# A change to a kernel

A Trainium2 kernel in raw Bass. Each change is traced through the code before it is run; then its result is given, and at the end why.

## The inputs

From the reference program:

~~~python
D_MODEL = 1024
BATCH = 1
SEQ = 512
DEPTH = 1
CHUNK = 64
Q_BLOCK = 128
N_MEM = 256
MIX_WIDTH = D_MODEL
FOX_WIDTH = MIX_WIDTH // 2
HGRN_WIDTH = MIX_WIDTH - FOX_WIDTH
FOX_HEAD_DIM = 64
FOX_HEADS = FOX_WIDTH // FOX_HEAD_DIM
HGRN_KEY_DIM = 128
HGRN_HEADS = HGRN_WIDTH // HGRN_KEY_DIM
HGRN_VAL_DIM = HGRN_WIDTH // HGRN_HEADS
X_HEADS = 4
X_HEAD_DIM = D_MODEL // X_HEADS
D_FF = 4 * D_MODEL
EPS = 1e-6
SPLITS = (FOX_WIDTH, FOX_WIDTH, FOX_WIDTH, FOX_HEADS, HGRN_WIDTH, HGRN_WIDTH, HGRN_WIDTH, HGRN_WIDTH)
IN_COLS = sum(SPLITS)
DEPTH_2 = 2
GRID_W = 64
POOL_WINDOWS = (2, 4, 8, 16)
N_POOL_GROUPS = 4
POOL_GROUP_DIM = D_MODEL // 8
POOL_DIM = N_POOL_GROUPS * POOL_GROUP_DIM
ATT_HEADS = 8
ATT_KV_HEADS = 2
ATT_HEAD_DIM = D_MODEL // 16
ATT_Q_DIM = ATT_HEADS * ATT_HEAD_DIM
ATT_KV_DIM = ATT_KV_HEADS * ATT_HEAD_DIM
ROPE_THETA = 10000.0
EVEN_IN_DIM = POOL_DIM + ATT_Q_DIM + 2 * ATT_KV_DIM
EVEN_MIX_DIM = POOL_DIM + ATT_Q_DIM
MLSTM_HEADS = 8
CONV_K = 5
def setup_inputs(seed=0):
    out = dict(first_inputs(seed))
    for name, value in second_inputs(seed + 1).items():
        if name != "x":
            out[name + "_2"] = value
    return out
def setup_inputs(seed=0):
    import zlib
    import numpy as np
    out = dict(_drawn_inputs(seed))
    spreads = {}
    factors = {'norm_mix_g': 3.332,
     'hgrn_lb_logits': 8.0,
     'hgrn_norm_g': 6.187,
     'norm_x_g': 8.0,
     'norm_mem_g': 8.0,
     'norm_ff_g': 2.985,
     'ev_b_pool_2': 6.106,
     'ev_q_gain_2': 8.0,
     'ev_k_gain_2': 8.0,
     'od_conv_b_2': 25.502}
    for name, (base, spread) in spreads.items():
        noise = np.random.default_rng([zlib.crc32(name.encode()), seed]).standard_normal(out[name].shape)
        drawn = base * np.exp(spread * noise) if base else spread * noise
        out[name] = __import__('jax').numpy.asarray(drawn.astype(out[name].dtype))
    for name, factor in factors.items():
        out[name] = (out[name] * factor).astype(out[name].dtype)
    return out
~~~

## The kernel

This version passes the check below. Parts that the changes do not touch are left out, as marked.

~~~python
from contextlib import ExitStack
import numpy as np
import concourse.bass as bass
from concourse import mybir
F32 = mybir.dt.float32
F32R = mybir.dt.float32r
BF16 = mybir.dt.bfloat16
U32 = mybir.dt.uint32
ALU = mybir.AluOpType
ACT = mybir.ActivationFunctionType
AX = mybir.AxisListType.X
P = 128
D = 1024
S = 512
KC = D // P
TB = S // P
# ... lines 17 to 21 left out
FOX_H, FOX_D = 8, 64
# ... lines 23 to 25 left out
GA_H = 8
# ... lines 27 to 37 left out
    def add(w, k0, kc, c0, cols, blocks=2):
# ... lines 39 to 43 left out
    for c0 in (0, 256, 512, 768):
        add("w_in", 0, KC, c0, UC)
    add("w_in", 0, KC, 1536, P, 1)
    for c0 in (1024, 1280, 2056, 2312, 1544, 1800, 3080, 3336, 2568, 2824):
        add("w_in", 0, KC, c0, UC)
    stage("out")
    for c0 in range(0, D, UC):
        add("w_out", 0, KC, c0, UC)
    stage("xkv")
    for c0 in range(0, 2 * D, UC):
        add("w_xkv", 0, KC, c0, UC)
    stage("xq")
    for c0 in range(0, D, UC):
        add("w_xq", 0, KC, c0, UC)
    stage("xo")
    for c0 in range(0, D, UC):
# ... lines 60 to 62 left out
        for c0 in range(g * D, (g + 1) * D, UC):
            add("w1", 0, KC, c0, UC)
        for c0 in range(0, D, UC):
            add("w2", g * KC, KC, c0, UC)
    stage("ev_in")
    for c0 in (1024, 512, 768, 0, 256):
        add("ev_w_in_2", 0, KC, c0, UC)
    stage("ev_out")
    for c0 in range(0, D, UC):
# ... lines 72 to 92 left out
UNITS, AT = plan()
N_UNITS = len(UNITS)
BLOCK0 = [sum(u[5] for u in UNITS[:n]) for n in range(N_UNITS + 1)]
BY_ACT = [u[0].startswith("ffn_w1") for u in UNITS for _ in range(u[5])]
TAKEN = [sum(not x for x in BY_ACT[:b]) for b in range(len(BY_ACT) + 1)]
SILUS = [sum(x for x in BY_ACT[:b]) for b in range(len(BY_ACT) + 1)]
FOX_UNIT = 7
FOX_FILL = (BLOCK0[FOX_UNIT], BLOCK0[AT["out"][0]])
# ... lines 101 to 106 stand in the diff
    if FOX_FILL[0] <= b < FOX_FILL[1]:
        return 2 + b % 2
    return 4 + b % 2 if V_FILL[0] <= b < V_FILL[1] else b % 4
def last_in_bank(b):
    return b - 2 if FOX_FILL[0] <= b < FOX_FILL[1] or V_FILL[0] + 2 <= b < V_FILL[1] else b - 4
Q0 = {}
_q = 0
for _name, _count in (("mix_norm", 8), ("mix", 8), ("mem", 8), ("x_norm", 8), ("x_att", 8), ("ff1_norm", 8),
                      ("ff1_u", 32), ("ev_norm", 8), ("ev_mix", 8), ("ff2_0_norm", 8), ("ff2_0_u", 22),
                      ("od_norm", 8), ("od_mix", 8), ("ff2_1_norm", 8), ("ff2_1_u", 22)):
    Q0[_name] = _q
    _q += _count
ATT = {
    "fox": dict(heads=FOX_H, step0=0, pv0=0, pvh=1, q0=Q0["mix"], col0=0),
# ... lines 121 to 126 left out
PR_RING = 4
# ... lines 128 to 152 left out
def bass_block_pair(nc, a, out):
    BASE = 16512
    top = [0]
    def place(name, shape, dt, offset=None):
        size = int(np.prod(shape[1:])) * (2 if dt == BF16 else 4)
        if offset is None:
            offset = top[0]
            top[0] += -(-size // 32) * 32
        return nc.alloc_sbuf_tensor_at(name, shape, dt, offset=BASE + offset), offset
# ... lines 162 to 165 left out
    hnH, HN = place("hnH", [P, KC, S], F32R)
    hnL = place("hnL", [P, KC, S], F32R)[0]
    uH, UHOFF = place("uH", [P, KC, S], F32R)
    uL, ULOFF = place("uL", [P, KC, S], F32R)
# ... lines 170 to 182 left out
    R, ROFF = [], []
# ... lines 184 to 194 left out
    AR = top[0]
    assert BASE + AR + 57600 <= 229344, AR
    ident = cst[:, C_IDENT, :]
    ones = cst[:, C_ONES, :]
    eps = small[:, 0:1]
    nmax = small[:, 4:8]
# ... lines 201 to 210 left out
    hstat = small[:, 72:104]
    hrs = small[:, 104:136]
    nmraw = small[:, 136:140]
# ... lines 214 to 224 left out
    vrow = place("vrow", [P, P], F32, AR + 16384)[0]
    brow = place("brow", [P, P], F32, AR + 16896)[0]
    fv = place("fv", [P, TB, 512], F32, AR + 16384)[0]
    gq = place("gq", [P, HG_H, S], F32, AR + 24576)[0]
# ... lines 229 to 235 stand in the diff
    qe = [place(f"qe{o}", [P, S], F32R, AR + 2048 * o)[0] for o in range(4)]
    qd = [place(f"qd{o}", [P, S], F32R, AR + 8192 + 2048 * o)[0] for o in range(4)]
    ke = [place(f"ke{o}", [P, S], F32R, UHOFF + 2048 * o)[0] for o in range(4)]
    kdd = [place(f"kdd{o}", [P, S], F32R, SQOFF[0] if o == 3 else ULOFF + 2048 * o)[0] for o in range(4)]
# ... lines 240 to 243 left out
    frow = [place(f"frow{i}", [FOX_H, S], F32, o)[0] for i, o in enumerate((ROFF[1], ROFF[0], TOFF[1]))]
# ... lines 245 to 248 left out
    dd = [place(f"dd{i}", [P, 8, S], F32, HN + 16384 * i)[0] for i in range(2)]
# ... lines 250 to 255 left out
    lnH = [place(f"lnH{i}", [P, TB, P], F32R, o)[0] for i, o in enumerate((ROFF[0], SSOFF))]
    lnL = [place(f"lnL{i}", [P, TB, P], F32R, o)[0] for i, o in enumerate((ROFF[1], GSOFF))]
# ... lines 258 to 264 left out
    xq = place("xq", [P, KC, S], F32, AR + 32768)[0]
    mdump = place("mdump", [P, D], F32, HN)[0]
    xdump = place("xdump", [P, D], F32, AR + 20480)[0]
    mT = [place(f"mT{i}", [P, M_MEM], F32, ROFF[i])[0] for i in range(2)]
    adaw = [place(f"adaw{i}", [P, KC, UC], F32, AR + 8192 * i)[0] for i in range(ADA_RING)]
# ... lines 270 to 276 stand in the diff
    gqe = [place(f"gqe{o}", [P, S], F32R, UHOFF + 8192 + 2048 * o)[0] for o in range(4)]
    gqd = [place(f"gqd{o}", [P, S], F32R, ULOFF + 8192 + 2048 * o)[0] for o in range(4)]
    cosb = place("cosb", [P, S], F32, AR + 25088)[0]
    sinb = place("sinb", [P, S], F32, AR + 27136)[0]
    icnt = place("icnt", [P, 4, S], F32, AR + 29184)[0]
# ... lines 282 to 315 left out
    with ExitStack() as ctx:
        ps = [ctx.enter_context(nc.psum_tensor(f"ps{i}", [P, S], F32)) for i in range(8)]
        def sem(name):
            return ctx.enter_context(nc.semaphore(name))
# ... lines 320 to 322 left out
        blk_taken = sem("blk_taken")
        op_t, op_hi, op_lo = sem("op_t"), sem("op_hi"), sem("op_lo")
        sq_done, sq_added, sum_done, root_done, inv_done, bc_done = (
            sem("sq_done"), sem("sq_added"), sem("sum_done"), sem("root_done"), sem("inv_done"), sem("bc_done"))
        cst_in, csts_in, x_in, vec_in, vec_tr, vec_cols = sem("cst_in"), sem("csts_in"), [sem(f"x_in{i}") for i in range(TB)], sem("vec_in"), sem("vec_tr"), sem("vec_cols")
        x_tr, x_cols, x_last = sem("x_tr"), sem("x_cols"), sem("x_last")
        setup, setup_d = sem("setup"), sem("setup_d")
        dstep = sem("dstep")
        astep = sem("astep")
        gstep = sem("gstep")
        sc_done, mx_done, ex_done, pn_done, tp_done, pt_done, pv_done = (
            sem("sc_done"), sem("mx_done"), sem("ex_done"), sem("pn_done"), sem("tp_done"), sem("pt_done"), sem("pv_done"))
        f_hi = sem("f_hi")
        f_l, f_rows, f_out, f_bc = sem("f_l"), sem("f_rows"), sem("f_out"), [sem(f"f_bc{i}") for i in range(2)]
        lvl_in = sem("lvl_in")
        h_act, h_fk, h_ln = sem("h_act"), sem("h_fk"), sem("h_ln")
        h_in, h_cast, h_lt, h_lh, h_ll, h_x = sem("h_in"), sem("h_cast"), sem("h_lt"), sem("h_lh"), sem("h_ll"), sem("h_x")
        h_e, h_q, h_k, h_pl, h_at = sem("h_e"), sem("h_q"), sem("h_k"), sem("h_pl"), sem("h_at")
        h_qb, h_kd, h_kt, h_kts, h_sp, h_st, h_o, h_os = (
            sem("h_qb"), sem("h_kd"), sem("h_kt"), sem("h_kts"), sem("h_sp"), sem("h_st"), sem("h_o"), sem("h_os"))
        h_sq, h_sum, h_rs, h_inv, h_bc = sem("h_sq"), sem("h_sum"), sem("h_rs"), sem("h_inv"), sem("h_bc")
        mem_in, m_root, m_n, m_tr, m_t = sem("mem_in"), sem("m_root"), sem("m_n"), sem("m_tr"), sem("m_t")
        ada_in = [sem(f"ada_in{i}") for i in range(ADA_RING)]
        ada_step = sem("ada_step")
        ada_acc, ada_mm, mod_done = sem("ada_acc"), sem("ada_mm"), sem("mod_done")
        relu_done, silu_done = sem("relu_done"), sem("silu_done")
        e_ms, e_root, e_inv = sem("e_ms"), sem("e_root"), sem("e_inv")
        e_bc = sem("e_bc")
        v_tr, v_row = sem("v_tr"), sem("v_row")
        ev_in, g_sq, g_sum, g_rs, g_n, g_rot, g_roped, g_dup, g_kd = (
# ... lines 353 to 358 stand in the diff
        mrow_out, bc_in = sem("mrow_out"), [sem(f"bc_in{i}") for i in range(BC_RING)]
        l_qk, l_w, l_a, l_wm, l_o, l_h = sem("l_qk"), sem("l_w"), sem("l_a"), sem("l_wm"), sem("l_o"), sem("l_h")
        n_sq, n_sum, n_rs, n_inv, n_h, n_tr, n_g = (
            sem("n_sq"), sem("n_sum"), sem("n_rs"), sem("n_inv"), sem("n_h"), sem("n_tr"), sem("n_g"))
        o_tr, o_cp, o_out = sem("o_tr"), sem("o_cp"), sem("o_out")
# ... lines 364 to 474 left out
        def _(pool):
            def low(n, value=None):
                _, _, kc, _, c, _ = UNITS[n]
                pool.wait_ge(w_hi, (n if value is None else value) + 1)
                for k0, k1 in ((0, kc // 2), (kc // 2, kc)):
                    nc.gpsimd.tensor_tensor(wL[n % 2][:, k0:k1, 0:c], raw[n % 2][:, k0:k1, 0:c],
                                            wH[n % 2][:, k0:k1, 0:c].bitcast(F32), ALU.subtract).then_inc(w_lo, 1)
            def lows(first, last):
                for n in range(first, last):
                    low(n)
# ... lines 485 to 500 left out
            lows(AT["out"][0] + 2, AT["ff1"][0])
# ... lines 502 to 504 left out
                    if u == 1:
                        second_low("ff1", n0 + u, i * 8 + (n0 + u))
                    else:
                        low(n0 + u, i * 8 + (n0 + u))
# ... lines 509 to 519 stand in the diff
                    n_out = S + 16 - 2 * half + 1
                    if g:
                        pool.wait_ge(gstep, g)
                    dst = pw[lev % 2]
                    nc.gpsimd.tensor_tensor(dst[:, 0:n_out], src[:, 0:n_out], src[:, half:half + n_out], ALU.add).then_inc(gstep, 1)
                    g += 1
                    src, half = dst[:], 2 * half
                off = 8 - w // 2
                pool.wait_ge(gstep, g)
                nc.gpsimd.tensor_tensor(pd[:, grp, :], src[:, off:off + S], icnt[:, grp, :], ALU.mult).then_inc(gstep, 1)
# ... lines 530 to 535 stand in the diff
                    for u in range(12):
                        if u == 1:
                            second_low(f"ff2_{layer}", n0 + u, i * 12 + (n0 + u))
                        else:
                            low(n0 + u, i * 12 + (n0 + u))
                lows(n0 + 24, n0 + 34)
            lows(AT["ev_out"][0] + 1, AT["ff2_0"][0])
# ... lines 543 to 546 left out
            lows(n + 2, n + 11)
# ... lines 548 to 576 left out
        def _(act):
            acts = [0]
            def chain(ins):
                acts[0] += 1
                ins.then_inc(astep, 1)
                act.wait_ge(astep, acts[0])
# ... lines 583 to 628 left out
            def attention(kind, beside={}):
                c = ATT[kind]
                ns = c["heads"] * TB
                width = {"cross": M_MEM, "grid": S}[kind]
                late = 3 if kind == "grid" else 0
                for s in range(ns + 7 + late):
                    g = c["step0"] + s
                    if s < ns:
                        i = s % TB
                        act.wait_ge(mx_done, g + 1)
                        act.wait_ge(tp_done, g - PR_RING + 1)
                        m = g % PR_RING
                        nc.scalar.activation(pr[m][:, 0:width], ps[4 + g % 2][:, 0:width], ACT.Exp, bias=nmax[:, m:m + 1],
                                             accum_out=rsum[:, m:m + 1]).then_inc(ex_done, 1)
                    t = s - 3
                    if 0 <= t < ns:
                        h, i = t // TB, t % TB
                        nj = width // P
                        act.wait_ge(tp_done, c["step0"] + t + 1)
                        if i == 0 and h >= 2:
                            act.wait_ge(pv_done, c["pv0"] + c["pvh"] * (h - 1))
                        nc.scalar.activation(pT[h % 2][:, 0:nj, i * P:(i + 1) * P],
                                             ps[6 + (c["step0"] + t) % 2][:, 0:nj * P].rearrange("p (j t) -> p j t", j=nj),
                                             ACT.Copy).then_inc(pt_done, 1)
                    if s in beside:
                        beside[s]()
# ... lines 655 to 660 stand in the diff
            def fox_attention():
                ns = FOX_H * TB
                for s in range(ns + 7):
                    if s < ns:
                        m, w = s % PR_RING, (s % TB + 1) * P
                        act.wait_ge(mx_done, s + 1)
                        nc.scalar.activation(fpr[m][:, 0:w], fpr[m][:, 0:w], ACT.Exp, bias=nmax[:, m:m + 1],
                                             accum_out=rsum[:, m:m + 1]).then_inc(ex_done, 1)
                    t = s - 3
                    if 0 <= t < ns:
                        w = (t % TB + 1) * P
                        act.wait_ge(tp_done, t + 1)
                        if t % TB == 0 and t >= 2 * TB:
                            act.wait_ge(pv_done, t // TB - 1)
                        nc.scalar.activation(probs(t // TB, t % TB), ps[6 + t % 2][:, 0:w].rearrange("p (b t) -> p b t", t=P),
                                             ACT.Copy).then_inc(pt_done, 1)
                    if s % TB == 1 and s // TB < FOX_H:
                        high(FOX_UNIT + 1 + s // TB)
                    if s == 10:
                        act.wait_ge(blk_taken, TAKEN[FOX_FILL[0] + 4])
# ... lines 681 to 837 left out
            n0, b0, q0 = AT["ff1"][0], AT["ff1"][1], Q0["ff1_u"]
# ... lines 839 to 868 left out
            def head_norm_roots(ps_):
# ... lines 870 to 872 left out
                for p in ps_:
                    nc.scalar.activation(gs[:, HEAD_ORDER[p], :], gs[:, HEAD_ORDER[p], :], ACT.Exp, scale=-0.5).then_inc(g_rs, 1)
# ... lines 875 to 887 left out
            def queries_high(o):
                act.wait_ge(g_roped, o + 2)
                nc.scalar.activation(gqe[o][0:64, :], evq[0:64, o, :], ACT.Copy)
                nc.scalar.activation(gqd[o][64:128, :], evq[64:128, o, :], ACT.Copy).then_inc(g_qh, 1)
            queries_high(0)
            for j in range(2):
                act.wait_ge(g_dup, j + 1)
                nc.scalar.activation(kdH[:, j, :], ps[DUP_BANK[j]][:], ACT.Copy).then_inc(g_kd, 1)
            queries_high(1)
# ... lines 897 to 903 stand in the diff
                n0, b0 = AT[name]
                q0 = Q0[name + "_u"]
                t0, s0 = TAKEN[b0], SILUS[b0]
                def pair(p, i=None):
                    last = 0 if i is not None else 1
                    n, b = n0 + 24 * last + 2 * p, b0 + 48 * last + 4 * p
                    taken = None if i is None else i * 16
                    for c in range(2):
                        act.wait_ge(blk_done, add(None if i is None else i * 24, b + c + 1))
                        act.wait_ge(blk_taken, add(taken, TAKEN[b] - 1 + c))
                        nc.scalar.activation(R[c][:], ps[(b + c) % 4][:], ACT.Silu).then_inc(silu_done, 1)
                    high(n + 2, i, 12, 24)
                    for c in range(2):
                        act.wait_ge(blk_taken, add(taken, TAKEN[b + 2 + c + 1]))
                        nc.scalar.activation(uH[:, 2 * p + c, :], T[(q0 + c) % 2][:], ACT.Copy).then_inc(op_hi, 1)
# ... lines 919 to 985 left out
            for h in range(ML_H):
                for d in range(2):
# ... lines 988 to 991 left out
                    for j in range(TB):
                        lo, hi = (j * P, S) if d == 0 else (0, (j + 1) * P)
                        row = h + 32 * d
                        nc.scalar.activation(wt[s % 4][j][:], bcr[s % BC_RING][:, lo:hi], ACT.Exp,
                                             bias=ccol[:, j, row:row + 1]).then_inc(l_w, 1)
# ... lines 997 to 1018 left out
        def _(dve):
            steps = [0]
            def chain(ins):
                steps[0] += 1
                ins.then_inc(dstep, 1)
                dve.wait_ge(dstep, steps[0])
# ... lines 1025 to 1059 left out
            def low_op(q, dstL, src, dstH, bias=None):
                dve.wait_ge(op_hi, q + 1)
                if bias is None:
                    nc.vector.tensor_tensor(dstL, src, dstH.bitcast(F32), ALU.subtract).then_inc(op_lo, 1)
                else:
                    nc.vector.scalar_tensor_tensor(out=dstL, in0=src, scalar=bias, in1=dstH.bitcast(F32),
                                                   op0=ALU.add, op1=ALU.subtract).then_inc(op_lo, 1)
# ... lines 1067 to 1094 left out
            def residual(b, j, gate=None, value=None):
                dve.wait_ge(blk_done, (b if value is None else value) + 1)
                if gate is None:
                    nc.vector.tensor_tensor(xT[:, j, :], ps[b % 4][:], xT[:, j, :], ALU.add).then_inc(blk_taken, 1)
                else:
                    nc.vector.scalar_tensor_tensor(out=xT[:, j, :], in0=ps[b % 4][:], scalar=gate(j), in1=xT[:, j, :],
                                                   op0=ALU.mult, op1=ALU.add).then_inc(blk_taken, 1)
            def attention(kind, beside={}):
                c = ATT[kind]
                ns = c["heads"] * TB
                width = {"cross": M_MEM, "grid": S}[kind]
                late = 3 if kind == "grid" else 0
                for s in range(ns + 8 + late):
                    g = c["step0"] + s
                    if s < ns:
                        h, i = s // TB, s % TB
                        m = g % PR_RING
                        dve.wait_ge(sc_done, g + 1)
                        chain(nc.vector.tensor_reduce(nmraw[:, m:m + 1], ps[4 + g % 2][:, 0:width], AX, ALU.max))
                        nc.vector.tensor_scalar(nmax[:, m:m + 1], nmraw[:, m:m + 1], -1.0, None, ALU.mult).then_inc(mx_done, 1)
                    if 1 <= s <= ns:
                        m = (g - 1) % PR_RING
                        dve.wait_ge(ex_done, g)
                        chain(nc.vector.reciprocal(rinv[:, m:m + 1], rsum[:, m:m + 1]))
                        nc.vector.tensor_scalar(pr[m][:, 0:width], pr[m][:, 0:width], rinv[:, m:m + 1], None, ALU.mult).then_inc(pn_done, 1)
                    if s in beside:
                        beside[s]()
# ... lines 1122 to 1127 stand in the diff
                    if s < ns:
                        h, m, w = s // TB, s % PR_RING, (s % TB + 1) * P
                        dve.wait_ge(sc_done, s + 1)
                        if s >= PR_RING:
                            dve.wait_ge(tp_done, s - PR_RING + 1)
                        dve.wait_ge(f_bc[h % 2], 16 * (h // 2 + 1))
                        chain(nc.vector.tensor_tensor_reduce(fpr[m][:, 0:w], ps[4 + s % 2][:, 0:w], fbc[h % 2][:, 0:w], 1.0, -3.0e38,
                                                             ALU.subtract, ALU.max, nmraw[:, m:m + 1]))
                        nc.vector.tensor_scalar(nmax[:, m:m + 1], nmraw[:, m:m + 1], -1.0, None, ALU.mult).then_inc(mx_done, 1)
                    if 1 <= s <= ns:
                        m, w = (s - 1) % PR_RING, ((s - 1) % TB + 1) * P
                        dve.wait_ge(ex_done, s)
                        chain(nc.vector.reciprocal(rinv[:, m:m + 1], rsum[:, m:m + 1]))
# ... lines 1141 to 1344 left out
            q0 = Q0["ff1_u"]
# ... lines 1346 to 1364 left out
            def plus_one(layer):
                done = (4, 7)[layer]
                dve.wait_ge(mod_done, done)
                half = slice(48 * layer, 48 * layer + 48)
# ... lines 1369 to 1436 left out
            def take_pool(j):
                take(b + 6 + j, pu[:, j, 8:8 + S], ps[(b + 6 + j) % 4][:])
# ... lines 1439 to 1443 left out
            take_head(b + 4, 3)
            head_gain(1)
            head_gain(2)
            dve.wait_ge(ev_in, 64)
# ... lines 1448 to 1454 stand in the diff
            take_pool(1)
            rotate(1)
            rotate(2)
            def queries_low(o):
                dve.wait_ge(g_qh, o + 1)
                nc.vector.tensor_tensor(gqe[o][64:128, :], evq[0:64, o, :], gqe[o][0:64, :].bitcast(F32), ALU.subtract)
                nc.vector.tensor_tensor(gqd[o][0:64, :], evq[64:128, o, :], gqd[o][64:128, :].bitcast(F32),
                                        ALU.subtract).then_inc(g_ql, 1)
            def keys_low(j):
                dve.wait_ge(g_kd, j + 1)
                nc.vector.tensor_tensor(kdL[:, j, :], ps[DUP_BANK[j]][:], kdH[:, j, :].bitcast(F32), ALU.subtract).then_inc(g_kl, 1)
            queries_low(0)
            take_pool(2)
# ... lines 1468 to 1471 left out
            queries_low(1)
            def pool_scaled(j):
                dve.wait_ge(p_mm, j + 1)
                nc.vector.tensor_scalar(T[j % 2][:], ps[3 * (j % 2)][:], cols[:, V_BPOOL + j:V_BPOOL + j + 1],
# ... lines 1476 to 1482 stand in the diff
            residual_and_sums(b, "ff2_0", mcol(mod, 0, 2))
            def gated_ffn(layer):
                name = f"ff2_{layer}"
                n0, b0 = AT[name]
                q0 = Q0[name + "_u"]
                def pair(p, i=None):
                    last = 0 if i is not None else 1
                    blocks, chunks = (None, None) if i is None else (i * 24, i * 8)
                    for c in range(2):
                        b, q = b0 + 48 * last + 4 * p + 2 + c, q0 + 16 * last + 2 * p + c
                        dve.wait_ge(silu_done, add(chunks, SILUS[b - 2] + 1))
                        dve.wait_ge(blk_done, add(blocks, b + 1))
                        dve.wait_ge(op_lo, add(chunks, q - 1))
                        nc.vector.tensor_tensor(T[(q0 + c) % 2][:], ps[b % 4][:], R[c][:], ALU.mult).then_inc(blk_taken, 1)
                    for c in range(2):
                        q = q0 + 16 * last + 2 * p + c
                        dve.wait_ge(op_hi, add(chunks, q + 1))
                        nc.vector.tensor_tensor(uL[:, 2 * p + c, :], T[(q0 + c) % 2][:], uH[:, 2 * p + c, :].bitcast(F32),
                                                ALU.subtract).then_inc(op_lo, 1)
# ... lines 1502 to 1594 left out
            def heads_out(h, d):
# ... lines 1596 to 1603 left out
                for i in range(TB):
                    num = ps[6 + i // 2][:, (i % 2) * 129:(i % 2) * 129 + ML_V]
                    dst = hs[:, i, h * P:(h + 1) * P]
# ... lines 1607 to 1663 left out
            for o in range(2 * TB):
                tb, half = o // 2, o % 2
# ... lines 1666 to 1668 left out
        def _(pe):
# ... lines 1670 to 1728 left out
            def token_block(n, b, tbs, xh, xl, c0=0, width=UC, whole=True):
                bank_free(b)
                for ks in (range(KC),) if whole else (range(KC // 2), range(KC // 2, KC)):
                    if ks[0]:
                        unit_whole(n)
                    for pos, tb in enumerate(tbs):
                        ts = slice(tb * P, (tb + 1) * P)
# ... lines 1736 to 1744 left out
            def norm_sum(name, twice=False):
# ... lines 1746 to 1750 left out
                for x in range(TB * n):
                    if x % TB == 0:
                        pe.wait_ge(sq_done, SQ0[name] + 7 * n + x // TB + 1)
                    last = sq[(SQ0[name] + 7 * n + x // TB) % 2]
# ... lines 1755 to 1771 left out
            def attention(kind):
                c = ATT[kind]
                ns = c["heads"] * TB
                if kind == "cross":
                    pe.wait_ge(blk_taken, TAKEN[BLOCK0[AT["xo"][0]]])
                def scores(g, h, i):
                    hp, blk, ts = (h % 2) * 64, h // 2, slice(i * P, (i + 1) * P)
                    dst = ps[4 + g % 2]
                    if g >= 2:
                        pe.wait_ge(ex_done, g - 1)
                    if kind == "cross":
                        nc.tensor.matmul(dst[:, 0:M_MEM], xq[:, 2 * h, ts], xk[:, 2 * h, :], start=True, stop=False)
                        ins = nc.tensor.matmul(dst[:, 0:M_MEM], xq[:, 2 * h + 1, ts], xk[:, 2 * h + 1, :], start=False, stop=True)
                    else:
                        if i == 0 and h % 4 == 0:
                            pe.wait_ge(g_kl, h // 4 + 1)
                        if i == 0 and h % 2 == 0:
                            pe.wait_ge(g_ql, blk + 1)
                        q = (gqe, gqd)[h % 2][blk]
                        nc.tensor.matmul(dst[:], q[:, ts], kdH[:, h // 4, :], start=True, stop=False)
                        ins = nc.tensor.matmul(dst[:], q[:, ts], kdL[:, h // 4, :], start=False, stop=True)
                    ins.then_inc(sc_done, 1)
                def values(h, j=None):
                    hp = (h % 2) * 64
                    if not j:
                        pe.wait_ge(pt_done, c["step0"] + TB * h + TB)
                    if kind == "cross":
                        for cc in range(2):
                            if h:
                                pe.wait_ge(op_lo, c["q0"] + 2 * (h - 1) + cc + 1)
                            for m in range(2):
                                ins = nc.tensor.matmul(ps[cc][:], xv[:, m, h * UC + cc * P:h * UC + (cc + 1) * P],
                                                       pT[h % 2][:, m, :], start=(m == 0), stop=(m == 1))
                            ins.then_inc(pv_done, 1)
                        return
                    if h == 0 and j == 0:
                        pe.wait_ge(v_row, 1)
                        pe.wait_ge(blk_taken, TAKEN[BLOCK0[AT["ev_out"][0]]])
                    if j == 0 and h % 2 == 0 and h >= 4:
                        pe.wait_ge(op_lo, c["q0"] + MIX_OUT[h // 2 - 2] + 1)
                    ins = nc.tensor.matmul(ps[OUT_BANK["grid"] + h // 2 % 2][hp:hp + 64, :], evv[:, j, (h // 4) * 64:(h // 4) * 64 + 64],
                                           pT[h % 2][:, j, :], start=(j == 0), stop=(j == TB - 1))
                    if j == TB - 1:
                        ins.then_inc(pv_done, 1)
                for s in range(ns + (4 if kind == "cross" else 7)):
# ... lines 1817 to 1819 left out
                    if 0 <= t < ns:
                        g, i = c["step0"] + t, t % TB
                        nj = {"cross": 2, "grid": TB}[kind]
                        pe.wait_ge(pn_done, g + 1)
                        if g >= 2:
                            pe.wait_ge(pt_done, g - 1)
                        for j in range(nj):
                            ins = nc.tensor.transpose(ps[6 + g % 2][:, j * P:(j + 1) * P], pr[g % PR_RING][:, j * P:(j + 1) * P], ident)
                        ins.then_inc(tp_done, 1)
                    if kind == "grid" and s in POOL_STEP:
                        pool_product(POOL_STEP.index(s))
                    if kind == "grid" and s >= 7:
# ... lines 1832 to 1837 stand in the diff
                if tb == TB - 1:
                    ins.then_inc(x_tr, 1)
            for tb in range(TB):
                if tb == TB - 1:
                    pe.wait_ge(vec_in, 16 * 19)
                    nc.tensor.transpose(ps[5][:, 0:V_ROWS], vrow[0:V_ROWS, :], ident[0:V_ROWS, 0:V_ROWS]).then_inc(vec_tr, 1)
                    nc.tensor.transpose(ps[5][:, 128:224], brow[0:96, :], ident[0:96, 0:96]).then_inc(vec_tr, 1)
# ... lines 1845 to 1859 left out
            def recurrence_units():
                for u in range(FOX_UNIT, AT["out"][0]):
                    unit_ready(u)
                    unit_whole(u)
                    for c in range(2):
                        b = BLOCK0[u] + c
                        bank_free(b)
                        for k in range(2 * KC if u >= FOX_UNIT + 6 else KC):
                            w = wH[u % 2], wL[u % 2]
                            if u >= FOX_UNIT + 6:
                                pos, k = k // KC, k % KC
                                ts = slice((2 * c + pos) * P, (2 * c + pos + 1) * P)
# ... lines 1872 to 1874 left out
                                last = end and pos == 1
                            else:
# ... lines 1877 to 1879 left out
                                end, last = k in (KC // 2 - 1, KC - 1), k == KC - 1
# ... lines 1881 to 1884 left out
            def fox_attention():
                ns = FOX_H * TB
                beside = recurrence_units()
                pe.wait_ge(blk_taken, TAKEN[FOX_FILL[0]])
                for s in range(ns + 4):
                    if s < ns:
                        h, i = s // TB, s % TB
                        o, ts, w = h // 2, slice(i * P, (i + 1) * P), (i + 1) * P
                        own = slice((h % 2) * 64, (h % 2) * 64 + 64)
                        q, k = (qe, qd)[h % 2][o], (ke, kdd)[h % 2][o]
                        dst = ps[4 + s % 2]
# ... lines 1896 to 1923 left out
            def decays(h, x):
# ... lines 1925 to 1936 left out
                dst = ps[4 + (x + 1) % 2]
# ... lines 1938 to 2123 left out
            pe.wait_ge(blk_taken, TAKEN[BLOCK0[n] + 2])
            for tb in range(TB):
                ins = nc.tensor.transpose(ps[4][:, tb * P:(tb + 1) * P], evf[:, tb * P:(tb + 1) * P], ident)
            ins.then_inc(v_tr, 1)
            feature_unit(n + 3, hnH, hnL, between=lambda: head_norm_sums((3, 4)))
            rotations((1, 2))
            feature_unit(n + 4, hnH, hnL, between=keys_twice)
            def pool_product(j):
# ... lines 2132 to 2139 stand in the diff
                feature_unit(n, uH, uL, need=mixed if u == 0 else None, whole=True)
            def gated_ffn(layer):
                name = f"ff2_{layer}"
                n0, b0 = AT[name]
                q0 = Q0[name + "_u"]
                with pe.Fori(0, 2) as i:
                    for u in range(12):
# ... lines 2147 to 2150 left out
                        else:
                            feature_unit(n0 + u, uH, uL, need=(lambda k: i * 8 + (q0 + k + 1)) if u == 8 else None,
# ... lines 2153 to 2185 left out
            def values_beside():
                for u in range(10, 13):
                    unit_ready(n + u)
                    unit_whole(n + u)
                    for c in range(2):
                        b = BLOCK0[n + u] + c
                        bank_free(b)
                        for x in range(2 * KC):
                            pos, k = x // KC, x % KC
                            ts = slice((2 * c + pos) * P, (2 * c + pos + 1) * P)
# ... lines 2196 to 2201 left out
            def out_rows(h, d):
# ... lines 2203 to 2207 left out
                for i in range(TB):
                    dst = ps[6 + i // 2][:, (i % 2) * 129:(i % 2) * 129 + 129]
# ... lines 2210 to 2238 left out
            beside = values_beside()
# ... lines 2240 to 2257 left out
            for u, n in enumerate(range(*ranges("od_out"))):
                feature_unit(n, uH, uL, need=chunks_of(Q0["od_mix"]) if u == 0 else None,
                             beside=transposes_beside if u == 0 else None)
# ... lines 2261 to 2263 left out
            for o in range(2 * TB):
                tb, half = o // 2, o % 2
# ... lines 2266 to 2270 left out
def constants():
# ... lines 2272 to 2274 left out
    half = np.arange(P) // 64
# ... lines 2276 to 2327 left out
~~~

## The check

Each version is built for the chip and then run in the instruction-level simulator with its race detector on. The run must end, and the outputs must be finite and agree with the reference within bounds. A version can fail by a data race, a semaphore race, a deadlock, NaN or inf, wrong values, a read of memory that it has not written, or a refusal by the build. The simulator fills memory that was never written with NaN and refuses most reads of bytes that still belong to an earlier tile. The race detector takes semaphore waits and drains, with what follows from them, as order. Queue order serves between TensorE's matmuls and transposes, except in the row-tile case below; on another engine it does not order a compute instruction's write after an earlier compute instruction's read, whatever the distance. It also counts as data races, when nothing orders them, two engines on one PSUM bank and 32-partition quadrant, reads included; two matmuls from different row tiles of one tiling mode into one bank and quadrant; and two Pool instructions in which different Q7 cores both read or both write the same 16 partitions, the cores being counted from each operand's start partition. A wait on an engine's compute instruction covers its earlier compute instructions. Most reads of SBUF or PSUM bytes last written under another tensor's name are refused, padding included.

## Change 1, to the kernel above

~~~diff
--- before.py
+++ after.py
@@ -101,6 +101,8 @@
 MIX_OUT = (0, 3, 6, 7)
 MIX_POOL = (1, 2, 4, 5)
 POOL_STEP = (17, 19, 25, 27)
+SUMS_STEP = (11, 21, 29, 35)
+SUMS_BANK = (3, 0, 0, 3)
 OUT_BANK = {"cross": 0, "grid": 1}
 V_FILL = (BLOCK0[AT["od_in"][0] + 10], BLOCK0[AT["od_in"][0] + 13])
 def bank(b):
@@ -229,7 +231,7 @@
     gk = place("gk", [P, HG_H, S], F32, AR + 32768)[0]
     gi = place("gi", [P, TB, 512], F32, AR + 40960)[0]
     gg = place("gg", [P, HG_H, S], F32, AR + 49152)[0]
-    pr = [place(f"pr{i}", [P, S], F32, HN + (26624 if i == 3 else 2048 * i))[0] for i in range(PR_RING)]
+    pr = [place(f"pr{i}", [P, S], F32, HN + (22528 if i == 3 else 2048 * i))[0] for i in range(PR_RING)]
     pT = [place(f"pT{i}", [P, TB, S], F32, HN + 6144 + 8192 * i)[0] for i in range(2)]
     fpr = R + [ssum, gsum]
     fpT = place("fpT", [P, 20 * P], F32, ULOFF + 6144)[0]
@@ -270,7 +272,12 @@
     adacc = [place(f"adacc{i}", [P, UC], F32, AR + 8192 * ADA_RING + 1024 * i)[0] for i in range(2)]
     pu = place("pu", [P, 4, S + 24], F32, AR)[0]
     evq = place("evq", [P, 5, S], F32, AR + 8704)[0]
-    evv = place("evv", [P, TB, P], F32, AR + 18944)[0]
+    gpH = [place(f"gpH{i}", [P, TB, S], F32R, HN + 6144 + 8192 * i)[0] for i in range(2)]
+    gpL = [place(f"gpL{i}", [P, TB, S], F32R, o)[0] for i, o in enumerate((HN + 24576, AR + 8704))]
+    gsc = place("gsc", [P, S], F32, AR + 16896)[0]
+    gvp = place("gvp", [P, 2, TB, 5 * 64], F32R, ROFF[1])[0]
+    gout = R[0]
+    gsx = place("gsx", [P, S], F32, AR + 25088)[0]
     evf = R[0]
     kdH = place("kdH", [P, 2, S], F32R, AR + 20992)[0]
     kdL = place("kdL", [P, 2, S], F32R, AR + 51968)[0]
@@ -353,6 +360,8 @@
             sem("ev_c_in"), sem("g_sq"), sem("g_sum"), sem("g_rs"), sem("g_n"), sem("g_rot"), sem("g_roped"), sem("g_dup"), sem("g_kd"))
         g_qh, g_ql, g_kl = sem("g_qh"), sem("g_ql"), sem("g_kl")
         p_done, p_mm = sem("p_done"), sem("p_mm")
+        g_pad, g_pl, g_inv, g_sx, g_bc, g_sc, g_out, v_hi = (
+            sem("g_pad"), sem("g_pl"), sem("g_inv"), sem("g_sx"), sem("g_bc"), sem("g_sc"), sem("g_out"), sem("v_hi"))
         gain_in, c_pad, c_y, c_silu, o_sig = sem("gain_in"), sem("c_pad"), sem("c_y"), sem("c_silu"), sem("o_sig")
         r_g, r_sel, r_i, r_abs, r_ln, r_rows, r_em, r_tr, r_cols = (
             sem("r_g"), sem("r_sel"), sem("r_i"), sem("r_abs"), sem("r_ln"), sem("r_rows"), sem("r_em"), sem("r_tr"), sem("r_cols"))
@@ -509,11 +518,26 @@
             n = AT["ev_in"][0]
             low(n)
             pool.wait_ge(e_inv, 1)
-            lows(n + 1, AT["ev_out"][0] + 1)
+            lows(n + 1, n + 3)
+            for half in range(2):
+                nc.gpsimd.memset(gvp[:, half, :, 0:64].bitcast(F32), 0.0)
+                nc.gpsimd.memset(gvp[:, half, :, 128:192].bitcast(F32), 0.0)
+                nc.gpsimd.memset(gvp[:, half, :, 256:320].bitcast(F32), 0.0).then_inc(g_pad, 1)
+            lows(n + 3, AT["ev_out"][0] + 1)
             pool.wait_ge(ev_in, 64)
             pool.wait_ge(mx_done, ATT["grid"]["step0"] + 10)
+            def inverse_sums(o):
+                pool.wait_ge(g_inv, o + 1)
+                if o:
+                    pool.wait_ge(g_bc, o)
+                nc.gpsimd.tensor_copy(gsx.rearrange("p (i h c) -> p i h c", i=TB, h=2),
+                                      hrs[:, 8 * o:8 * o + 8].rearrange("p (h i x) -> p i h x", h=2, x=1).to_broadcast(
+                                          [P, TB, 2, 64])).then_inc(g_sx, 1)
+            inverse_sums(0)
             g = 0
             for grp, w in enumerate(WINDOWS):
+                if grp == 3:
+                    inverse_sums(1)
                 pool.wait_ge(blk_taken, TAKEN[BLOCK0[AT["ev_in"][0]] + 7 + grp])
                 src, half = pu[:, grp, :], 1
                 for lev in range(grp + 1):
@@ -530,6 +554,8 @@
                 g += 1
                 pool.wait_ge(gstep, g)
                 nc.gpsimd.tensor_tensor(pd[:, grp, :], pd[:, grp, :], pu[:, grp, 8:8 + S], ALU.subtract).then_inc(p_done, 1)
+            inverse_sums(2)
+            inverse_sums(3)
             def gated_ffn(layer):
                 n0 = AT[f"ff2_{layer}"][0]
                 with pool.Fori(0, 2) as i:
@@ -655,6 +681,38 @@
                     for o in outputs(kind, s - 5 - late):
                         act.wait_ge(pv_done, c["pv0"] + (o + 1 if kind == "cross" else 2 * o + 2))
                         nc.scalar.activation(uH[:, c["col0"] + o, :], ps[OUT_BANK[kind] + o % 2][:], ACT.Copy).then_inc(op_hi, 1)
+            def grid_attention(beside):
+                step0 = ATT["grid"]["step0"]
+                ns = GA_H * TB
+                for s in range(ns + 10):
+                    g = step0 + s
+                    if s < ns:
+                        act.wait_ge(mx_done, g + 1)
+                        act.wait_ge(tp_done, g - PR_RING + 1)
+                        m = g % PR_RING
+                        nc.scalar.activation(pr[m][:], ps[4 + g % 2][:], ACT.Exp, bias=nmax[:, m:m + 1],
+                                             accum_out=hstat[:, s:s + 1]).then_inc(ex_done, 1)
+                    t = s - 3
+                    if 0 <= t < ns:
+                        h, i = t // TB, t % TB
+                        act.wait_ge(tp_done, step0 + t + 1)
+                        if i == 0 and h >= 2:
+                            act.wait_ge(pv_done, ATT["grid"]["pv0"] + h - 1)
+                        nc.scalar.activation(gpH[h % 2][:, :, i * P:(i + 1) * P],
+                                             ps[6 + (step0 + t) % 2][:].rearrange("p (j t) -> p j t", j=TB),
+                                             ACT.Copy).then_inc(pt_done, 1)
+                    if s - 1 in SUMS_STEP:
+                        o = SUMS_STEP.index(s - 1)
+                        act.wait_ge(g_bc, o + 1)
+                        if o:
+                            act.wait_ge(g_out, o)
+                        nc.scalar.activation(gsc[:], ps[SUMS_BANK[o]][:], ACT.Copy).then_inc(g_sc, 1)
+                    if s in beside:
+                        beside[s]()
+                    if s >= 16 and s % 8 == 0:
+                        o = s // 8 - 2
+                        act.wait_ge(g_out, o + 1)
+                        nc.scalar.activation(uH[:, 4 + o, :], gout[:], ACT.Copy).then_inc(op_hi, 1)
             def probs(h, i):
                 blocks = fpT.rearrange("p (b t) -> p b t", t=P)
                 return blocks[:, i:4 * i + 1:3, :] if h % 2 == 0 else blocks[:, 7 + 3 * i:8 + 4 * i, :]
@@ -897,7 +955,7 @@
             def pool_high(j):
                 tq[0] += 1
                 high_op(Q0["ev_mix"] + MIX_POOL[j], uH[:, j, :], T[j % 2][:], (op_t, tq[0]))
-            attention("grid", {2: lambda: queries_high(2), 6: lambda: queries_high(3),
+            grid_attention({2: lambda: queries_high(2), 5: lambda: queries_high(3),
                                **{s + 1: lambda j=j: pool_high(j) for j, s in enumerate(POOL_STEP)}})
             def gated_ffn(layer):
                 name = f"ff2_{layer}"
@@ -1122,6 +1180,42 @@
                     for o in outputs(kind, s - 6 - late):
                         low_op(c["q0"] + (MIX_OUT[o] if kind == "grid" else o), uL[:, c["col0"] + o, :],
                                ps[OUT_BANK[kind] + o % 2][:], uH[:, c["col0"] + o, :])
+            def grid_attention(beside):
+                step0 = ATT["grid"]["step0"]
+                ns = GA_H * TB
+                for s in range(ns + 10):
+                    t = s - 4
+                    if 0 <= t < ns:
+                        h, i = t // TB, t % TB
+                        dve.wait_ge(pt_done, step0 + t + 1)
+                        if i == 0 and h >= 2:
+                            dve.wait_ge(pv_done, ATT["grid"]["pv0"] + h - 1)
+                        ts = slice(i * P, (i + 1) * P)
+                        nc.vector.tensor_tensor(gpL[h % 2][:, :, ts], ps[6 + (step0 + t) % 2][:].rearrange("p (j t) -> p j t", j=TB),
+                                                gpH[h % 2][:, :, ts].bitcast(F32), ALU.subtract).then_inc(g_pl, 1)
+                    if s < ns:
+                        g = step0 + s
+                        m = g % PR_RING
+                        dve.wait_ge(sc_done, g + 1)
+                        chain(nc.vector.tensor_reduce(nmraw[:, m:m + 1], ps[4 + g % 2][:], AX, ALU.max))
+                        nc.vector.tensor_scalar(nmax[:, m:m + 1], nmraw[:, m:m + 1], -1.0, None, ALU.mult).then_inc(mx_done, 1)
+                    if s >= 9 and s % 8 == 1 and s < ns + 8:
+                        o = s // 8 - 1
+                        dve.wait_ge(ex_done, step0 + 8 * o + 8)
+                        if o < 4:
+                            nc.vector.reciprocal(hrs[:, 8 * o:8 * o + 8], hstat[:, 8 * o:8 * o + 8]).then_inc(g_inv, 1)
+                    if s in beside:
+                        beside[s]()
+                    if s >= 15 and s % 8 == 7:
+                        o = s // 8 - 1
+                        dve.wait_ge(pv_done, ATT["grid"]["pv0"] + 2 * o + 2)
+                        dve.wait_ge(g_sc, o + 1)
+                        if o:
+                            dve.wait_ge(op_lo, Q0["ev_mix"] + MIX_OUT[o - 1] + 1)
+                        nc.vector.tensor_tensor(gout[:], ps[1 + o % 2][:], gsc[:], ALU.mult).then_inc(g_out, 1)
+                    if s >= 17 and s % 8 == 1:
+                        o = s // 8 - 2
+                        low_op(Q0["ev_mix"] + MIX_OUT[o], uL[:, 4 + o, :], gout[:], uH[:, 4 + o, :])
             def fox_attention(beside):
                 ns = FOX_H * TB
                 for s in range(ns + 8):
@@ -1448,7 +1542,12 @@
             rotate(0)
             take_head(b + 5, 4)
             dve.wait_ge(v_tr, 1)
-            nc.vector.tensor_copy(evv[:], ps[4][:].rearrange("p (a c) -> p a c", a=TB)).then_inc(v_row, 1)
+            def value_part(half):
+                return gvp[:, half, :, 64:320].rearrange("p a (k c) -> p a k c", c=P)[:, :, :, 0:64]
+            values_in = ps[4][:].rearrange("p (a k c) -> p a k c", a=TB, k=2)
+            nc.vector.tensor_copy(value_part(0), values_in).then_inc(v_hi, 1)
+            dve.wait_ge(v_hi, 1)
+            nc.vector.tensor_tensor(value_part(1), values_in, value_part(0).bitcast(F32), ALU.subtract).then_inc(v_row, 1)
             take_pool(0)
             head_gain(3)
             head_gain(4)
@@ -1476,7 +1575,7 @@
                                         cols[:, V_SPOOL + j:V_SPOOL + j + 1], ALU.add, ALU.mult).then_inc(op_t, 1)
             def pool_low(j):
                 low_op(Q0["ev_mix"] + MIX_POOL[j], uL[:, j, :], T[j % 2][:], uH[:, j, :])
-            attention("grid", {0: lambda: take_pool(3), 4: lambda: queries_low(2), 8: lambda: queries_low(3),
+            grid_attention({0: lambda: take_pool(3), 4: lambda: queries_low(2), 7: lambda: queries_low(3),
                                **{s + 1: lambda j=j: pool_scaled(j) for j, s in enumerate(POOL_STEP)},
                                **{s + 2: lambda j=j: pool_low(j) for j, s in enumerate(POOL_STEP)}})
             n, b = AT["ev_out"]
@@ -1832,6 +1931,67 @@
                         values((s - 7) // TB, (s - 7) % TB)
                     if kind == "cross" and s >= 4 and (s - 4) % TB == TB - 1:
                         values((s - 4) // TB)
+            def grid_attention():
+                step0, pv0, q0 = ATT["grid"]["step0"], ATT["grid"]["pv0"], Q0["ev_mix"]
+                ns = GA_H * TB
+                def scores(s):
+                    g, h, i = step0 + s, s // TB, s % TB
+                    if g >= 2:
+                        pe.wait_ge(ex_done, g - 1)
+                    if i == 0 and h % 4 == 0:
+                        pe.wait_ge(g_kl, h // 4 + 1)
+                    if i == 0 and h % 2 == 0:
+                        pe.wait_ge(g_ql, h // 2 + 1)
+                    q, ts = (gqe, gqd)[h % 2][h // 2], slice(i * P, (i + 1) * P)
+                    nc.tensor.matmul(ps[4 + g % 2][:], q[:, ts], kdH[:, h // 4, :], start=True, stop=False)
+                    nc.tensor.matmul(ps[4 + g % 2][:], q[:, ts], kdL[:, h // 4, :], start=False, stop=True).then_inc(sc_done, 1)
+                def transposes(t):
+                    g = step0 + t
+                    pe.wait_ge(ex_done, g + 1)
+                    if t >= 2:
+                        pe.wait_ge(pt_done, g - 1)
+                        pe.wait_ge(g_pl, t - 1)
+                    for j in range(TB):
+                        ins = nc.tensor.transpose(ps[6 + g % 2][:, j * P:(j + 1) * P], pr[g % PR_RING][:, j * P:(j + 1) * P], ident)
+                    ins.then_inc(tp_done, 1)
+                def inverse_sums(o):
+                    pe.wait_ge(g_sx, o + 1)
+                    if o:
+                        pe.wait_ge(op_lo, q0 + MIX_POOL[o if o > 1 else 0] + 1)
+                    else:
+                        pe.wait_ge(blk_taken, TAKEN[BLOCK0[AT["ev_out"][0]]])
+                    for i in range(TB):
+                        ins = nc.tensor.transpose(ps[SUMS_BANK[o]][:, i * P:(i + 1) * P], gsx[:, i * P:(i + 1) * P], ident)
+                    ins.then_inc(g_bc, 1)
+                def values(h, j):
+                    if j == 0:
+                        pe.wait_ge(pt_done, step0 + TB * h + TB)
+                        pe.wait_ge(g_pl, TB * h + TB)
+                        if h == 0:
+                            pe.wait_ge(v_row, 1)
+                            pe.wait_ge(g_pad, 2)
+                            pe.wait_ge(blk_taken, TAKEN[BLOCK0[AT["ev_out"][0]]])
+                        if h % 2 == 0 and h >= 4:
+                            pe.wait_ge(g_out, h // 2 - 1)
+                    c0 = h // 4 * P + (64 if h % 2 == 0 else 0)
+                    dst = ps[1 + h // 2 % 2]
+                    first, last = h % 2 == 0 and j == 0, h % 2 == 1 and j == TB - 1
+                    nc.tensor.matmul(dst[:], gvp[:, 0, j, c0:c0 + P], gpH[h % 2][:, j, :], start=first, stop=False)
+                    nc.tensor.matmul(dst[:], gvp[:, 0, j, c0:c0 + P], gpL[h % 2][:, j, :], start=False, stop=False)
+                    ins = nc.tensor.matmul(dst[:], gvp[:, 1, j, c0:c0 + P], gpH[h % 2][:, j, :], start=False, stop=last)
+                    if j == TB - 1:
+                        ins.then_inc(pv_done, 1)
+                for s in range(ns + 7):
+                    if s < ns:
+                        scores(s)
+                    if 0 <= s - 3 < ns:
+                        transposes(s - 3)
+                    if s in POOL_STEP:
+                        pool_product(POOL_STEP.index(s))
+                    if s in SUMS_STEP:
+                        inverse_sums(SUMS_STEP.index(s))
+                    if s >= 7:
+                        values((s - 7) // TB, (s - 7) % TB)
             pe.wait_ge(cst_in, 16)
             def chunk_transpose(tb, j):
                 ins = nc.tensor.transpose(ps[j][:, tb * P:(tb + 1) * P], xtok[:, tb, j * P:(j + 1) * P], ident)
@@ -2132,8 +2292,11 @@
                 pe.wait_ge(p_done, j + 1)
                 if j >= 2:
                     pe.wait_ge(op_lo, Q0["ev_mix"] + MIX_POOL[j - 2] + 1)
+                if j in (1, 2):
+                    pe.wait_ge(g_sc, j)
                 nc.tensor.matmul(ps[3 * (j % 2)][:], wpool[:, j, :], pd[:, j, :], start=True, stop=True).then_inc(p_mm, 1)
-            attention("grid")
+            grid_attention()
+            pe.wait_ge(g_sc, GA_H // 2)
             def mixed(k):
                 return Q0["ev_mix"] + max((MIX_POOL + MIX_OUT)[:k + 1]) + 1
             for u, n in enumerate(range(*ranges("ev_out"))):
~~~

### Trace

**Step 1. Hunks in order.**
- Constants: `SUMS_STEP = (11, 21, 29, 35)` and `SUMS_BANK = (3, 0, 0, 3)`.
- `pr[3]` moves to HN+22528.
- `evv` goes. New: `gpH[0/1]` at HN+6144 and HN+14336, `gpL` at HN+24576 and AR+8704, `gsc` at AR+16896, `gvp` at ROFF[1] (10240 B), `gout = R[0]`, and `gsx` on cosb's bytes (AR+25088).
- Eight semaphores are added.
- Pool: six memsets of the `gvp` padding, and `inverse_sums(o)`, which broadcasts `hrs` into `gsx`.
- ACT: `grid_attention` does exp, copies to `gpH`, copies the sums to `gsc`, and copies `gout` to `uH`. `queries_high(3)` moves from 6 to 5.
- DVE: `grid_attention` computes `gpL`, max, reciprocals, `gout` and `uL`. `queries_low(3)` moves from 8 to 7. The value split goes into `gvp`.
- PE: `grid_attention` has scores, transposes, sums transposes and three matmuls per value block; `pool_product` gains a `g_sc` wait.

**Step 2. Layout at HN.** `pr0..2` end at 6144, `gpH[0]` fills 6144..14336, `gpH[1]` 14336..22528, `pr3` 22528..24576, and `gpL[0]` 24576..32768. hnH and hnL are 16384 B each, so the end is exact and nothing new collides with a neighbour.

**Step 3. Layout at AR.** `evq` has five chunks of 2048 B from AR+8704: chunk 3 is AR+14848..16896 and chunk 4 is 16896..18944. `gpL[1]` is `[P, TB, S]`, AR+8704..16896, so its index j lies exactly on `evq[:, j, :]`. `gsc` is `evq[:, 4, :]`. The queries are still read from `evq` inside the attention loop, so the order of those reads against the first `gpL[1]` write needs a trace.

**Step 4. Padded values.** `gvp[:, half, :, 64:320]` seen as k=2, c=128, first 64, gives columns 64..128 and 192..256. The memsets cover 0..64, 128..192 and 256..320. Even h=0 takes c0=64: values in outputs 0..63, zeros above. Odd h=1 takes c0=0: zeros, then values. h=4 takes 192 and h=5 takes 128, both right. All 320 columns are written, under the name `gvp`, before `v_row` 1 and `g_pad` 2, which `values(0, 0)` waits for. The group is opened once, by `first = h % 2 == 0 and j == 0`, and the 24 matmuls cover the same bank. What lies after R[1] in memory is in left-out lines.

**Step 5. Sums, o=0.** DVE at s=9 waits `ex_done` step0+8, then increments `g_inv`. Pool needs `mx_done` step0+10 (DVE s=9) and `g_inv` 1, and writes `gsx`. PE at s=11 waits `g_sx` 1 and transposes into bank 3. ACT at s=12 waits `g_bc` 1 and writes `gsc`. DVE at s=15 waits `pv_done` for h=1 (PE s=14) and `g_sc` 1. No engine waits on something later in this chain.

**Step 6. Sums, o=1..3, and the shared banks.** The `op_lo` order on DVE is out0 at s=17, pool0 19, pool1 21, out1 25, pool2 27, pool3 29, out2 33, out3 41, which matches MIX_OUT and MIX_POOL. PE at s=21 waits q0+2, reached at DVE s=19, before writing bank 0. `pool_product(1)` waits `g_sc` 1 for bank 3, and `pool_product(2)` waits `g_sc` 2 for bank 0. At s=29, q0+5 comes from DVE s=27; at s=35, q0+6 from s=29. `gout` is rewritten only after `op_lo` of its last reader. Banks and `gout` hold.

**Step 7. Last trips.** PE runs s to 38 and `values(7, 3)` is s=38. DVE at s=39 waits `pv_done` for h=7 and writes `gout`, ACT copies it at s=40, and DVE `low_op` is at s=41, the last step of `ns + 10`. Counts agree: no deadlock shows.

**Step 8. ACT's reads of evq before gpL[1] is written.** The first `gpL[1]` write is t=4 (h=1, i=0), at DVE s=8, after `dve.wait_ge(pt_done, step0 + 5)`. That increment is ACT's copy at its s=7, later on ACT than `queries_high(3)` at s=5. The wait covers ACT's earlier instructions, so those reads are ordered.

**Step 9. DVE's own reads of evq.** `queries_low(3)` runs as `beside[7]`, at the tail of DVE step 7. It reads `evq[0:64, 3, :]` and `evq[64:128, 3, :]` and increments `g_ql` to 4. What stands between it and the write at s=8? DVE's stream is: s=7 `gpL[0]` for t=3; reduce with `chain`; `nmax` with `mx_done`; `queries_low(3)` with `wait_ge(g_qh, 4)`; then s=8 `wait_ge(pt_done, step0 + 5)`; then
`nc.vector.tensor_tensor(gpL[h % 2][:, :, ts], ...)` with h=1, ts=0:128.
The `pv_done` wait is skipped, since h is 1. The `chain` of s=8 comes after the write, and that of s=7 before the reads. The write at j=3 covers AR+14848..15360 on all 128 partitions, bytes both subtractions read.

**Step 10. Can the order arrive through another engine?** `pt_done` step0+5 comes from ACT s=7, whose exp waited `mx_done` step0+8. That is DVE's `nmax` of s=7, issued before `queries_low(3)`. The copy waits `tp_done` step0+5 from PE s=7. There, `scores(7)` waits `ex_done` step0+6 and `transposes(4)` waits `ex_done` step0+5, `pt_done` and `g_pl` 3. `g_ql` 4 is first needed by `scores(24)`, and `scores(8)` needs only 2. No path leads from `g_ql` 4 to the write. `queries_low(2)` at s=4 is covered by the `chain` of s=5.

**Step 11. Does queue order suffice?** The check states that outside TensorE queue order does not order a compute instruction's write after an earlier compute instruction's read. The Trainium skill's page VectorE: DVE Perf Modes describes a drain between DVE ops but calls it a start-to-start gap, not a fence, so no completion order can be claimed from it. The gated feed-forward rewrites `T` only after its own `op_lo` wait, the kind of wait missing here.

**Step 12. Weighing.** Arithmetic, padding, banks and counts hold. The finding is DVE writing `gpL[1][:, 3, 0:128]` over `evq[:, 3, 0:128]` right after its own unawaited reads, present on every schedule. Numeric results would probably be right, but the detector should report a data race first. Residual doubt lies in the left-out neighbours of R[1].

Verdict before the run: it fails with a data race (chance of passing: 10 in 100).

### Result

The version failed with a data race.

~~~text
RaceCondition: Single-core race (core 0)
WRITE(gpL1_154) without proper synchronization with prior op READ(evq_150) which is DVE instruction #951, but this WRITE is only synchronized with DVE instructions through #950.
Prior Instruction I-5507 : DVE TensorTensor wait:S[g_qh]>=4 out=[dt.float32r@gqe3_163_set+32768:[[512, 64], [1, 512]]] in=[dt.float32@evq_150_set+1536:[[2560, 64], [1, 512]], dt.float32@gqe3_163_set:[[512, 64], [1, 512]]] op=AluOpType.subtract 
Current Instruction I-5510 : DVE TensorTensor wait:S[pt_done]>=53 out=[dt.float32r@gpL1_154_set:[[2048, 128], [512, 4], [1, 128]]] in=[dt.float32@ps6_set:[[512, 128], [1, 512]], dt.float32@gpH1_152_set:[[2048, 128], [512, 4], [1, 128]]] op=AluOpType.subtract  update:S[g_pl]++1
~~~

## Trying a fix

Step 9 already found this. I-5507, waiting on `g_qh` 4, is the first subtraction of `queries_low(3)` and reads `evq` as DVE #951. I-5510, waiting on `pt_done` 53 = 48 + 5, writes `gpL[1]` while synchronised only through #950. The repair must supply DVE's wait on `g_ql` 4.

~~~diff
--- before.py
+++ after.py
@@ -1192,4 +1192,6 @@
                             dve.wait_ge(pv_done, ATT["grid"]["pv0"] + h - 1)
                         ts = slice(i * P, (i + 1) * P)
+                        if t == TB:
+                            dve.wait_ge(g_ql, GA_H // 2)
                         nc.vector.tensor_tensor(gpL[h % 2][:, :, ts], ps[6 + (step0 + t) % 2][:].rearrange("p (j t) -> p j t", j=TB),
                                                 gpH[h % 2][:, :, ts].bitcast(F32), ALU.subtract).then_inc(g_pl, 1)
~~~

The four `queries_low` calls raise `g_ql` to 4, and the last stands in DVE step 7, before the wait in step 8. Its increment sits on the second subtraction and therefore covers both reads. `queries_high(3)` is in ACT step 5, so no deadlock arises. Space and counts stay as they were. The remaining risk is a later fault that this stop hid, likely where `gvp` runs past R[1] into neighbours whose lines are left out. Chance of passing: 80 in 100.

The patched version passed the check.

The run confirms that the added wait removes the reported race and that nothing printed or left out fails behind it; the patched version was not run on a chip. The patch cures the reported fault: the first `gpL[1]` write now waits for both subtractions, and nothing else changes. "The repair must supply DVE's wait on `g_ql` 4" is too strong: with `queries_low(3)` at step 6, the `chain` of s=7 would cover its reads.

## Why change 1 failed

The deciding rule is the check's: outside TensorE, queue order does not order a compute instruction's write after an earlier compute instruction's read, whatever the distance. Before the change no printed instruction of the grid attention wrote over the chunk that `queries_low(3)` reads, as there was no `gpL`, so its reads needed no wait there.

Whether a chip is harmed is not settled by a run. By the VectorE page's model a Vector instruction is held until every earlier one has finished when its first SBUF input starts in another quadrant than that of the last instruction that read SBUF. The second subtraction's first SBUF input, `evq[64:128, 3, :]`, starts in quadrant 2 and the write's, `gpH[1]`, in quadrant 0, so by that model the write is held even without the patch. The check does not count this hold as order.

The trace in hindsight. The forecast was right. Step 9 decided it by finding no wait between the reads of `queries_low(3)` and the overwrite, and step 10 by finding no path through another engine. Steps 2 to 7, on layout, padding, banks and last trips, hold. The doubt about what lies after R[1], which rested on left-out lines, is settled for the simulator: the patched version passed.

To carry over. When a new buffer is laid over one that the same non-TensorE engine still reads, trace the waits and drains before the first overwrite and check that one reaches the completion of the last read or of a later compute instruction of that engine, not merely that of the instruction issued before the read.
